# Transformer trunk with dilated attention, two gated FFNs and a state-space layer

A Trainium2 kernel in Tile, and a series of changes to it. Each change is traced through the code, then its result is given.

The kernel keeps a 512-token, 1024-wide activation transposed in SBUF and passes it through dilated attention, a gated FFN, a state-space layer, a second FFN and a final norm. Each weight unit is brought in by DMA on the sync queue and split into F32R high and low parts, and `mm3` accumulates three matmuls per chunk in one PSUM bank. PSUM is shared out as three `mm` banks, three `aux` banks and one two-bank `S` tile; most [128, 512] SBUF intermediates share the 46 slots of tag `t`. `weave` interleaves the stages of `attend` or `scan_group` with projection steps, so that the tensor engine has work while the other engines evacuate PSUM. Tile derives the semaphores from the reads and writes of each tile in code order, and a tile that finds no free slot waits for the release of an earlier one.

## The inputs

The reference program's inputs, by name, type and shape:

~~~text
x: float32 [1, 512, 1024]
mix_norm_w: float32 [2, 1024]
attn_w_qkv: float32 [1, 1024, 9216]
attn_w_o: float32 [1, 1024, 1024]
ssm_w_in: float32 [1, 1024, 6176]
ssm_conv_w: float32 [1, 4, 4096]
ssm_conv_b: float32 [1, 4096]
ssm_dt_bias: float32 [1, 32]
ssm_a_log: float32 [1, 32]
ssm_d: float32 [1, 32]
ssm_norm_w: float32 [1, 2048]
ssm_w_out: float32 [1, 2048, 1024]
ffn_norm_w: float32 [2, 1024]
ffn_w_up: float32 [2, 1024, 5632]
ffn_conv_w: float32 [2, 3, 5632]
ffn_conv_b: float32 [2, 5632]
ffn_w_down: float32 [2, 2816, 1024]
final_norm_w: float32 [1024]
~~~

## The kernel

This version passes the check below.

~~~python
import math
from contextlib import ExitStack
import numpy as np
import concourse.bass as bass
import concourse.tile as tile
from concourse import mybir
from concourse._compat import with_exitstack
F32 = mybir.dt.float32
F32R = mybir.dt.float32r
AF = mybir.ActivationFunctionType
ALU = mybir.AluOpType
P = 128
S = 512
D = 1024
KD = D // P
DFF = 2816
NFF = DFF // P
NH = 8
NG = 3
DIL = 4
HD = 128
ROPE = 32
THETA = 500000.0
NSH = 32
NSG = 8
NCH = S // P
EPS = 1e-5
NEG = -1e30
FF_PARTS = ((0, 8), (8, 8), (16, 6))
C_MIX = 0
C_FFN = C_MIX + 2 * KD
C_FIN = C_FFN + 2 * KD
C_GN = C_FIN + KD
C_SCW = C_GN + 16
C_SCB = C_SCW + 32 * 4
C_FCW = C_SCB + 32
C_FCB = C_FCW + 2 * 44 * 3
C_DSK = C_FCB + 2 * 44
C_DTB = C_DSK + 16
C_ALG = C_DTB + NSH
C_END = C_ALG + NSH
SWAP = [(i + 16) % 32 for i in range(32)]
@with_exitstack
def trunk(ctx: ExitStack, tc: tile.TileContext, A, out):
    nc = tc.nc
    V, SC, G, T = nc.vector, nc.scalar, nc.gpsimd, nc.tensor
    dma = nc.sync.dma_start
    cp = ctx.enter_context(tc.tile_pool(name="cp", bufs=1))
    wr = ctx.enter_context(tc.tile_pool(name="wr", bufs=4))
    wh = ctx.enter_context(tc.tile_pool(name="wh", bufs=4))
    k2 = ctx.enter_context(tc.tile_pool(name="k2", bufs=46))
    sm = ctx.enter_context(tc.tile_pool(name="sm", bufs=4))
    ps = ctx.enter_context(tc.tile_pool(name="ps", bufs=3, space=bass.MemoryType.PSUM))
    att = tc.tile_pool(name="att", bufs=2)
    s3 = att.__enter__()
    def mm_bank(name):
        return ps.tile([P, 512], F32, tag="mm", name=name, bufs=3)
    def aux_bank(name):
        return ps.tile([P, 512], F32, tag="aux", name=name, bufs=3)
    def two_banks(name):
        return ps.tile([P, 1024], F32, tag="S", name=name, bufs=1)
    def t2(name, dtype=F32):
        return k2.tile([P, 512], dtype, tag="t", name=name)
    par = cp.tile([P, C_END], F32, tag="par", name="par")
    ident = cp.tile([P, P], F32, tag="ident", name="ident")
    tri = cp.tile([P, P], F32, tag="tri", name="tri")
    sel_f = cp.tile([64, NSH], F32, tag="self", name="sel_f")
    sel = cp.tile([64, NSH], F32R, tag="sel", name="sel")
    ones = cp.tile([P, P], F32, tag="ones", name="ones")
    mhalf = cp.tile([P, 4], F32, tag="mhalf", name="mhalf")
    xh = [cp.tile([P, S], F32R, tag=f"xh{k}", name=f"xh{k}") for k in range(KD)]
    xl = [cp.tile([P, S], F32R, tag=f"xl{k}", name=f"xl{k}") for k in range(KD)]
    rbc = cp.tile([P, S], F32, tag="rbc", name="rbc")
    rcol = cp.tile([P, 4], F32, tag="rcol", name="rcol")
    dma(par[:, :C_FFN], A["par"][:, :C_FFN])
    V.memset(ones, 1.0)
    V.memset(mhalf, -0.5)
    def col(c):
        return par[:, c : c + 1]
    def load_unit(src, name, n=1024, pieces=1):
        raw = wr.tile([P, 1024], F32, tag="raw", name=f"raw_{name}")
        hi = wh.tile([P, 1024], F32R, tag="hi", name=f"hi_{name}")
        lo = wh.tile([P, 1024], F32R, tag="lo", name=f"lo_{name}")
        for i in range(pieces):
            s = slice(i * n // pieces, (i + 1) * n // pieces)
            dma(raw[:, s], src[:, s])
            SC.copy(hi[:, s], raw[:, s])
            V.tensor_tensor(lo[:, s], raw[:, s], hi.bitcast(F32)[:, s], op=ALU.subtract)
        return hi, lo
    def mm3(dst, hi, lo, at, rh, rl, first, last):
        w_h = hi[:, at * P : (at + 1) * P]
        w_l = lo[:, at * P : (at + 1) * P]
        T.matmul(dst, w_h, rh, start=first, stop=False)
        T.matmul(dst, w_h, rl, start=False, stop=False)
        T.matmul(dst, w_l, rh, start=False, stop=last)
    early = {}
    def project(src, name):
        if name in early:
            return early.pop(name)
        hi, lo = load_unit(src, name)
        t = mm_bank(name)
        for k in range(KD):
            mm3(t, hi, lo, k, xh[k], xl[k], k == 0, k == KD - 1)
        return t
    def norm_and_project(ssum, srcs):
        units = [(load_unit(src, name), mm_bank(name), name) for src, name in srcs]
        def part(i, ks):
            (hi, lo), t, _ = units[i]
            for k in ks:
                mm3(t, hi, lo, k, xh[k], xl[k], k == 0, k == KD - 1)
        with tc.manual_schedule(engines={mybir.EngineType.PE}):
            part(0, range(KD - 1))
            part(1, range(KD - 1))
            part(0, [KD - 1])
            part(1, [KD - 1])
            inv_rms(ssum, D, rcol)
            part(2, range(5))
            p = along_free(rcol, "rb")
            SC.copy(rbc, p)
            part(2, range(5, KD))
        for _, t, name in units:
            early[name] = t
    def prep(k, src, c_w, ssum):
        SC.activation(xh[k], src, AF.Copy, scale=col(c_w + k))
        V.scalar_tensor_tensor(
            xl[k], src, col(c_w + k), xh[k].bitcast(F32), op0=ALU.mult, op1=ALU.subtract
        )
        square(k, src, ssum)
    def square(k, src, ssum):
        if k == 0:
            SC.activation(ssum, src, AF.Square)
        else:
            sq = t2("sq")
            SC.activation(sq, src, AF.Square)
            G.tensor_tensor(ssum, ssum, sq, op=ALU.add)
    def inv_rms(ssum, n, r, more=None):
        p = aux_bank("ss")
        for j in range(4):
            js = slice(j * P, (j + 1) * P)
            T.matmul(p[:, j : j + 1], ssum[:, js], ones[:, 0:1], start=True, stop=more is None)
            if more is not None:
                T.matmul(p[:, j : j + 1], more[:, js], ones[:, 0:1], start=False, stop=True)
        ms = sm.tile([P, 4], F32, tag="ms", name="ms")
        V.tensor_scalar(ms, p[:, 0:4], 1.0 / n, EPS, op0=ALU.mult, op1=ALU.add)
        G.tensor_tensor(r, ms, mhalf, op=ALU.pow)
    def along_free(r, name):
        p = aux_bank(name)
        for j in range(4):
            T.matmul(
                p[:, j * P : (j + 1) * P], r[:, j : j + 1].to_broadcast([P, P]), ident,
                start=True, stop=True,
            )
        return p
    def down(n, load, ms, operand, kn, done):
        held = None
        def finish():
            m, p, hi, lo, at = held
            mm3(p, hi, lo, at + kn - 1, *operand(kn - 1), kn == 1, True)
            done(m, p)
        for m in ms:
            hi, lo, at = load(m)
            p = mm_bank(f"{n}{m}")
            for c in range(kn - 1):
                mm3(p, hi, lo, at + c, *operand(c), c == 0, False)
            if held:
                finish()
            held = (m, p, hi, lo, at)
        finish()
    vt = {}
    def v_steps(g, half, pieces=1):
        state = {}
        n = f"v{g}{half}"
        def load(u):
            if u not in state:
                state[u] = load_unit(A["wv"][(g * 2 + half) * 4 + u], f"{n}{u}", pieces=pieces)
            return state[u]
        def step(u):
            if u == 0:
                state["p"] = [mm_bank(f"{n}{j}") for j in range(3)] + [aux_bank(f"{n}3")]
            hi, lo = load(u)
            for j in range(4):
                js = slice(j * P, (j + 1) * P)
                for b in range(2):
                    k = 2 * u + b
                    bs = slice(b * 512, (b + 1) * 512)
                    p = state["p"][j]
                    T.matmul(p, xh[k][:, js], hi[:, bs], start=k == 0, stop=False)
                    T.matmul(p, xl[k][:, js], hi[:, bs], start=False, stop=False)
                    T.matmul(p, xh[k][:, js], lo[:, bs], start=False, stop=k == KD - 1)
            if u == 3:
                tiles = []
                for j in range(4):
                    v = t2(f"{n}_{j}")
                    SC.activation(v, state["p"][j], AF.Copy, scale=rcol[:, j : j + 1])
                    tiles.append(v)
                vt[g, half] = tiles
        return load, [lambda u=u: step(u) for u in range(4)]
    ssum = t2("ssum")
    load, first = v_steps(0, 0, 2)
    with tc.manual_schedule(engines={mybir.EngineType.SP}):
        for k in range(KD):
            xp = t2(f"xp{k}")
            dma(xp, A["xp"][k])
            prep(k, xp, C_MIX, ssum)
            if k % 2 == 0:
                load(k // 2)
            elif k < 7:
                first[k // 2]()
        dma(ident, A["ident"])
        dma(par[:, C_FFN:], A["par"][:, C_FFN:])
    inv_rms(ssum, D, rcol)
    first[3]()
    for f in v_steps(1, 0)[1]:
        f()
    rb = along_free(rcol, "rb")
    SC.copy(rbc, rb)
    cr = t2("cr")
    sr = t2("sr")
    dma(cr, A["ropec"])
    dma(sr[0:ROPE, :], A["ropes"])
    masks = []
    for r in range(DIL):
        mk = s3.tile([P, 768], F32, tag="mask", name=f"mask{r}", bufs=4)
        dma(mk, A["mask"][r])
        masks.append(mk)
    V.tensor_tensor(cr, cr, rbc, op=ALU.mult)
    V.tensor_tensor(sr[0:ROPE, :], sr[0:ROPE, :], rbc[0:ROPE, :], op=ALU.mult)
    dma(tri, A["tri"])
    dma(sel_f, A["sel"])
    V.tensor_copy(sel, sel_f)
    for f in v_steps(2, 0)[1]:
        f()
    qk = {}
    def qk_step(h, g, c):
        n = f"qk{h}{g}{c}"
        p = project(A["wqk"][(h * NG + g) * 2 + c], n)
        t = t2(n)
        V.tensor_tensor(t, p, cr, op=ALU.mult)
        rot = t2("rot" + n)
        V.stream_shuffle(rot[0:ROPE, :], p[0:ROPE, :], SWAP)
        G.tensor_tensor(rot[0:ROPE, :], rot[0:ROPE, :], sr[0:ROPE, :], op=ALU.mult)
        G.tensor_tensor(t[0:ROPE, :], t[0:ROPE, :], rot[0:ROPE, :], op=ALU.add)
        qk[h, g, c] = t
    def qk_steps(h):
        return [lambda g=g, c=c: qk_step(h, g, c) for g in range(NG) for c in range(2)]
    scale = HD ** -0.5
    oh, ol = [], []
    def attend(h):
        q, kk = ([qk[h, g, c] for g in range(NG)] for c in range(2))
        half = h // 4
        es = slice(h % 4 * P, (h % 4 + 1) * P)
        prs, pts = {}, {}
        po = aux_bank(f"po{h}")
        def scores(r):
            rs = slice(r * P, (r + 1) * P)
            sc = two_banks("sc")
            T.matmul(sc[:, 0:512], q[0][:, rs], kk[0], start=True, stop=True)
            T.matmul(sc[:, 512:640], q[1][:, rs], kk[1][:, rs], start=True, stop=True)
            T.matmul(sc[:, 640:768], q[2][:, rs], kk[2][:, rs], start=True, stop=True)
            pr = s3.tile([P, 768], F32, tag="pr", name="pr", bufs=2)
            st = sm.tile([P, 4], F32, tag="st", name="st")
            V.tensor_tensor_reduce(
                out=pr, in0=sc[:, 0:768], in1=masks[r], scale=1.0, scalar=NEG * 2,
                op0=ALU.add, op1=ALU.max, accum_out=st[:, 0:1],
            )
            V.tensor_scalar(st[:, 1:2], st[:, 0:1], -scale, None, op0=ALU.mult)
            SC.activation(pr, pr, AF.Exp, bias=st[:, 1:2], scale=scale, accum_out=st[:, 2:3])
            V.reciprocal(st[:, 3:4], st[:, 2:3])
            V.tensor_scalar(pr, pr, st[:, 3:4], None, op0=ALU.mult)
            prs[r] = pr
        def by_key(r):
            pt = s3.tile([P, 768], F32, tag="pt", name="pt", bufs=2)
            for a, n in ((0, 4), (4, 2)):
                pp = aux_bank("pp")
                for b in range(n):
                    T.transpose(pp[:, b * P : (b + 1) * P], prs[r][:, (a + b) * P : (a + b + 1) * P], ident)
                SC.copy(pt[:, a * P : (a + n) * P], pp[:, : n * P])
            pts[r] = pt
        def values(r):
            rs = slice(r * P, (r + 1) * P)
            for b in range(6):
                v = vt[0, half][b] if b < 4 else vt[b - 3, half][r]
                T.matmul(po[:, rs], v[:, es], pts[r][:, b * P : (b + 1) * P], start=b == 0, stop=b == 5)
        for r in range(DIL + 2):
            if r >= 2:
                values(r - 2)
            if 1 <= r <= DIL:
                by_key(r - 1)
            if r < DIL:
                scores(r)
            if r < DIL + 1:
                yield
        o_h, o_l = t2(f"oh{h}", F32R), t2(f"ol{h}", F32R)
        SC.copy(o_h, po)
        V.tensor_tensor(o_l, po, o_h.bitcast(F32), op=ALU.subtract)
        oh.append(o_h)
        ol.append(o_l)
    def weave(core, stages, fill):
        done = 0
        for i in range(stages):
            next(core, None)
            until = -(-len(fill) * (i + 1) // stages)
            for f in fill[done:until]:
                f()
            done = until
    wo_held = {}
    def wo_first(m):
        hi, lo = load_unit(A["wo"][m], f"wo{m}")
        p = mm_bank(f"wo{m}")
        for h in range(NH - 1):
            mm3(p, hi, lo, h, oh[h], ol[h], h == 0, False)
        wo_held[m] = (hi, lo, p)
    for f in qk_steps(0):
        f()
    for h in range(NH):
        if h < NH - 1:
            fill = qk_steps(h + 1)
            if 1 <= h <= 3:
                fill += v_steps(h - 1, 1)[1]
        else:
            fill = [lambda m=m: wo_first(m) for m in range(3)]
        weave(attend(h), DIL + 2, fill)
    att.__exit__(None, None, None)
    lp = ctx.enter_context(tc.tile_pool(name="lp", bufs=1, reuse_waits="tile"))
    xr = [lp.tile([P, S], F32, tag=f"xr{k}", name=f"xr{k}") for k in range(KD)]
    for k in range(KD):
        dma(xr[k], A["xt"][k])
    def natural(ap):
        return ap.rearrange("p (l r) -> p r l", r=DIL)
    ssum = t2("ssum1")
    for m in range(KD):
        if m not in wo_held:
            wo_first(m)
        hi, lo, p = wo_held[m]
        mm3(p, hi, lo, NH - 1, oh[-1], ol[-1], False, True)
        V.tensor_tensor(
            natural(xr[m]), natural(xr[m]), p.rearrange("p (r l) -> p r l", r=DIL), op=ALU.add
        )
        prep(m, xr[m], C_FFN, ssum)
    def conv(dst, src, c_w, c_b, taps):
        SC.activation(dst, src, AF.Identity, bias=col(c_b), scale=col(c_w + taps - 1))
        for j in range(1, taps):
            V.scalar_tensor_tensor(
                dst[:, j:], src[:, : S - j], col(c_w + taps - 1 - j), dst[:, j:],
                op0=ALU.mult, op1=ALU.add,
            )
    def ffn(layer, done):
        for part, (c0, cn) in enumerate(FF_PARTS):
            gh, gl = [], []
            for c in range(c0, c0 + cn):
                ab = []
                for gu in range(2):
                    i = 2 * c + gu
                    n = f"u{layer}_{i}"
                    p = project(A["wup"][layer * 44 + i], n)
                    us = t2("us" + n)
                    V.tensor_tensor(us, p, rbc, op=ALU.mult)
                    a = t2("a" + n)
                    conv(a, us, C_FCW + (layer * 44 + i) * 3, C_FCB + layer * 44 + i, 3)
                    ab.append(a)
                SC.activation(ab[0], ab[0], AF.Silu)
                G.tensor_tensor(ab[1], ab[0], ab[1], op=ALU.mult)
                g_h, g_l = t2(f"gh{c}", F32R), t2(f"gl{c}", F32R)
                SC.copy(g_h, ab[1])
                G.tensor_tensor(g_l, ab[1], g_h.bitcast(F32), op=ALU.subtract)
                gh.append(g_h)
                gl.append(g_l)
            n = cn * P
            def load(m):
                i = (layer * len(FF_PARTS) + part) * KD + m
                return (*load_unit(A["wdn"][i][:, :n], f"wd{i}", n), 0)
            def add(m, p):
                V.tensor_tensor(xr[m], xr[m], p, op=ALU.add)
                if part == len(FF_PARTS) - 1:
                    done(m)
            down(f"wd{layer}{part}", load, range(KD), lambda c: (gh[c], gl[c]), cn, add)
    def up_first(layer):
        return [(A["wup"][layer * 44 + i], f"u{layer}_{i}") for i in range(3)]
    norm_and_project(ssum, up_first(0))
    ssum_a = t2("ssum2")
    ffn(0, lambda m: prep(m, xr[m], C_MIX + KD, ssum_a))
    norm_and_project(ssum_a, [(A["wdt"], "wdt"), (A["win"][0], "xs00"), (A["win"][2], "b0")])
    def b3(ap, n):
        return ap.unsqueeze(3).to_broadcast([ap.shape[0], ap.shape[1], ap.shape[2], n])
    p = project(A["wdt"], "wdt")
    draw = t2("draw")
    V.tensor_tensor(draw[0:NSH, :], p[0:NSH, :], rbc[0:NSH, :], op=ALU.mult)
    pd = aux_bank("pd")
    for j in range(NCH):
        T.transpose(pd[:, j * NSH : (j + 1) * NSH], draw[0:NSH, j * P : (j + 1) * P], ident[0:NSH, 0:NSH])
    c3 = lambda ap: ap.rearrange("p (c h) -> p c h", c=NCH)
    def cst(name):
        return lp.tile([P, P], F32, tag=name, name=name)
    z, e, s1, sq1, po1, dtt, adt = (cst(n) for n in ("z", "e", "s1", "sq1", "po1", "dtt", "adt"))
    acs, dec, cdec, alg = (cst(n) for n in ("acs", "dec", "cdec", "alg"))
    V.tensor_tensor(
        c3(z), c3(pd[:, 0:P]), par[:, C_DTB : C_DTB + NSH].unsqueeze(1).to_broadcast([P, NCH, NSH]),
        op=ALU.add,
    )
    V.scalar_tensor_tensor(e, z, -1.0, z, op0=ALU.mult, op1=ALU.max)
    SC.activation(e, e, AF.Exp, scale=-1.0)
    V.tensor_scalar(s1, e, 2.0, None, op0=ALU.add)
    V.reciprocal(s1, s1)
    V.tensor_tensor(s1, s1, e, op=ALU.mult)
    V.tensor_tensor(sq1, s1, s1, op=ALU.mult)
    V.tensor_scalar(po1, sq1, 1.0 / 17, None, op0=ALU.mult)
    for i in range(7, 0, -1):
        V.scalar_tensor_tensor(po1, po1, 1.0 / (2 * i + 1), sq1, op0=ALU.add, op1=ALU.mult)
    V.scalar_tensor_tensor(po1, po1, 1.0, s1, op0=ALU.add, op1=ALU.mult)
    V.tensor_scalar(z, z, 0.0, None, op0=ALU.max)
    V.scalar_tensor_tensor(dtt, po1, 2.0, z, op0=ALU.mult, op1=ALU.add)
    SC.activation(alg[:, 0:NSH], par[:, C_ALG : C_ALG + NSH], AF.Exp)
    V.scalar_tensor_tensor(
        c3(adt), c3(dtt), -1.0, alg[:, 0:NSH].unsqueeze(1).to_broadcast([P, NCH, NSH]),
        op0=ALU.mult, op1=ALU.mult,
    )
    pa = aux_bank("pa")
    T.matmul(pa[:, 0:P], tri, adt, start=True, stop=True)
    T.matmul(pa[:, P : 2 * P], ones, adt, start=True, stop=True)
    V.tensor_copy(acs, pa[:, 0:P])
    V.tensor_tensor(dec, pa[:, P : 2 * P], acs, op=ALU.subtract)
    SC.activation(dec, dec, AF.Exp)
    SC.activation(cdec, pa[:, P : 2 * P], AF.Exp)
    pr_ = aux_bank("prow")
    ad2 = lp.tile([P, NCH, 64], F32, tag="ad2", name="ad2")
    V.tensor_copy(ad2[:, :, 0:NSH], c3(adt))
    V.tensor_copy(ad2[:, :, NSH:64], c3(adt))
    for c in range(NCH):
        T.matmul(pr_[0:64, c * P : (c + 1) * P], ad2[:, c, :], tri, start=True, stop=True)
    ar = lp.tile([64, S], F32R, tag="ar", name="ar")
    arh = t2("arh", F32R)
    V.tensor_copy(arh[0:64, :], pr_[0:64, :])
    V.tensor_copy(ar[0:32, :], arh.bitcast(F32)[0:32, :])
    V.tensor_tensor(ar[32:64, :], pr_[32:64, :], arh.bitcast(F32)[32:64, :], op=ALU.subtract)
    dt3, dec3, cd3 = c3(dtt), c3(dec), c3(cdec)
    def ssm_tile(i, c_conv, name):
        p = project(A["win"][i], name)
        us = t2("us" + name)
        V.tensor_tensor(us, p, rbc, op=ALU.mult)
        if c_conv is None:
            SC.activation(us, us, AF.Silu)
            return us
        a = t2("a" + name)
        conv(a, us, C_SCW + c_conv * 4, C_SCB + c_conv, 4)
        SC.activation(a, a, AF.Silu)
        return a
    def project_group(g, d):
        i = 6 * g
        return [
            lambda: d.update(x0=ssm_tile(i, 2 * g, f"xs{g}0")),
            lambda: d.update(b=ssm_tile(i + 2, 16 + g, f"b{g}")),
            lambda: d.update(c=ssm_tile(i + 3, 24 + g, f"c{g}")),
            lambda: d.update(x1=ssm_tile(i + 1, 2 * g + 1, f"xs{g}1")),
            lambda: d.update(z0=ssm_tile(i + 4, None, f"z{g}0")),
            lambda: d.update(z1=ssm_tile(i + 5, None, f"z{g}1")),
        ]
    two = lambda ap: ap.rearrange("p (h e) -> p h e", h=2)
    v4 = lambda ap, n=NCH: ap.rearrange("p (c h e) -> p c h e", c=n, h=2)
    def scan_group(g, d, ys):
        bt, ct, xs = d["b"], d["c"], (d["x0"], d["x1"])
        heads = [slice(4 * g + 2 * x, 4 * g + 2 * x + 2) for x in range(2)]
        xdt, xdd, prev, ee, lm = [], [], [], [], []
        def by_token(x):
            px = aux_bank("px")
            for c in range(NCH):
                T.transpose(px[:, c * P : (c + 1) * P], xs[x][:, c * P : (c + 1) * P], ident)
            t, u = t2("xdt"), t2("xdd")
            V.tensor_tensor(v4(t), v4(px), b3(dt3[:, :, heads[x]], 64), op=ALU.mult)
            V.tensor_tensor(
                v4(u[:, 0:384], 3), v4(t[:, 0:384], 3), b3(dec3[:, 0:3, heads[x]], 64), op=ALU.mult
            )
            xdt.append(t)
            xdd.append(u)
        def states(x):
            pst = aux_bank("pst")
            for c in range(3):
                cs = slice(c * P, (c + 1) * P)
                T.matmul(pst[:, cs], btok[:, cs], xdd[x][:, cs], start=True, stop=True)
            t = t2("prev")
            SC.copy(t[:, 0:P], pst[:, 0:P])
            for c in range(1, 3):
                now, was = slice(c * P, (c + 1) * P), slice((c - 1) * P, c * P)
                V.tensor_tensor(
                    two(t[:, now]), two(t[:, was]),
                    cd3[:, c, heads[x]].unsqueeze(2).to_broadcast([P, 2, 64]), op=ALU.mult,
                )
                V.tensor_tensor(t[:, now], t[:, now], pst[:, now], op=ALU.add)
            prev.append(t)
        def decays(x):
            e_ = t2("ee")
            for hp in range(2):
                h = heads[x].start + hp
                pab = aux_bank("pab")
                T.matmul(pab, sel[:, h : h + 1].to_broadcast([64, P]), ar, start=True, stop=True)
                t = t2("lm")
                for c in range(NCH):
                    cs = slice(c * P, (c + 1) * P)
                    V.tensor_scalar(
                        t[:, cs], pab[:, cs], acs[:, c * NSH + h : c * NSH + h + 1], 0.0,
                        op0=ALU.subtract, op1=ALU.min,
                    )
                half = slice(hp * 64, (hp + 1) * 64)
                SC.activation(e_[half, P:512], pab[half, P:512], AF.Exp)
                SC.activation(t, t, AF.Exp)
                G.tensor_tensor(t, t, cb, op=ALU.mult)
                lm.append(t)
            ee.append(e_)
        def outputs(x):
            py = two_banks("py")
            for c in range(1, NCH):
                T.matmul(
                    py[:, 512 + c * P : 512 + (c + 1) * P], prev[x][:, (c - 1) * P : c * P],
                    ct[:, c * P : (c + 1) * P], start=True, stop=True,
                )
            for hp in range(2):
                for c in range(NCH):
                    cs = slice(c * P, (c + 1) * P)
                    T.matmul(
                        py[hp * 64 : (hp + 1) * 64, cs],
                        xdt[x][:, c * P + hp * 64 : c * P + (hp + 1) * 64], lm[2 * x + hp][:, cs],
                        start=True, stop=True,
                    )
            yt = t2("yt")
            V.tensor_tensor(ee[x][:, P:512], ee[x][:, P:512], py[:, 512 + P : 1024], op=ALU.mult)
            V.scalar_tensor_tensor(
                yt, xs[x], col(C_DSK + 2 * g + x), py[:, 0:512], op0=ALU.mult, op1=ALU.add
            )
            V.tensor_tensor(yt[:, P:512], yt[:, P:512], ee[x][:, P:512], op=ALU.add)
            V.tensor_tensor(yt, yt, d[f"z{x}"], op=ALU.mult)
            sq = t2("gsq")
            SC.activation(sq, yt, AF.Square)
            return yt, sq
        by_token(0)
        pb = aux_bank("pb")
        for c in range(3):
            T.transpose(pb[:, c * P : (c + 1) * P], bt[:, c * P : (c + 1) * P], ident)
        btok = t2("btok")
        SC.copy(btok[:, 0:384], pb[:, 0:384])
        pc = aux_bank("pc")
        for c in range(NCH):
            cs = slice(c * P, (c + 1) * P)
            T.matmul(pc[:, cs], bt[:, cs], ct[:, cs], start=True, stop=True)
        cb = t2("cb")
        V.tensor_tensor(
            cb.rearrange("p (c i) -> p c i", c=NCH), pc.rearrange("p (c i) -> p c i", c=NCH),
            tri.unsqueeze(1).to_broadcast([P, NCH, P]), op=ALU.mult,
        )
        yield
        decays(0)
        states(0)
        by_token(1)
        yield
        y0, sq0 = outputs(0)
        decays(1)
        states(1)
        yield
        y1, sq1 = outputs(1)
        V.tensor_tensor(sq0, sq0, sq1, op=ALU.add)
        yield
        rg = sm.tile([P, 4], F32, tag="rg", name="rg")
        inv_rms(sq0, 2 * P, rg)
        yield
        prg = along_free(rg, "prg")
        for x, y in enumerate((y0, y1)):
            V.scalar_tensor_tensor(y, y, col(C_GN + 2 * g + x), prg, op0=ALU.mult, op1=ALU.mult)
            y_h, y_l = t2(f"yh{g}{x}", F32R), t2(f"yl{g}{x}", F32R)
            SC.copy(y_h, y)
            V.tensor_tensor(y_l, y, y_h.bitcast(F32), op=ALU.subtract)
            ys.append((y_h, y_l))
    ssum_b = t2("ssum3")
    def write_group(g, ys):
        units = {}
        def step(m):
            i, at = divmod(m, 4)
            if i not in units:
                units[i] = load_unit(A["wso"][2 * g + i], f"wso{g}{i}")
            hi, lo = units[i]
            p = mm_bank(f"wso{g}{m}")
            for c in range(2):
                mm3(p, hi, lo, at * 2 + c, *ys[2 * g + c], c == 0, c == 1)
            V.tensor_tensor(xr[m], xr[m], p, op=ALU.add)
            if g == NSG - 1:
                prep(m, xr[m], C_FFN + KD, ssum_b)
        return [lambda m=m: step(m) for m in range(KD)]
    ys = []
    tiles = [{} for _ in range(NSG)]
    ahead = [project_group(g, tiles[g]) for g in range(NSG)]
    write = [write_group(g, ys) for g in range(NSG)]
    for f in ahead[0]:
        f()
    fills = [(ahead[g + 1], write[g - 1] if g else []) for g in range(4)]
    fills += [(ahead[5], write[3]), (ahead[6], []), (ahead[7][:4], write[4]), (ahead[7][4:], write[5] + write[6])]
    for g, (a, w) in enumerate(fills):
        n = -(-len(w) // len(a))
        fill = []
        for i, f in enumerate(a):
            fill += [f] + w[i * n : (i + 1) * n]
        if g == NSG - 1:
            fill = a + w
        weave(scan_group(g, tiles[g], ys), 6, fill)
    for f in write[-1]:
        f()
    norm_and_project(ssum_b, up_first(1))
    ssum_c = t2("ssum4")
    last = {}
    def finish(m):
        if m < KD - 1:
            square(m, xr[m], ssum_c)
        else:
            last["sq"] = t2("sq")
            SC.activation(last["sq"], xr[m], AF.Square)
        w = t2(f"xw{m}")
        SC.activation(w, xr[m], AF.Copy, scale=col(C_FIN + m))
        last[m] = w
    ffn(1, finish)
    inv_rms(ssum_c, D, rcol, last["sq"])
    p = along_free(rcol, "rb")
    SC.copy(rbc, p)
    for k in range(KD):
        ot = t2("ot")
        if k % 3 == 1:
            G.tensor_tensor(ot, last[k], rbc, op=ALU.mult)
        else:
            V.tensor_tensor(ot, last[k], p, op=ALU.mult)
        dma(out[k], ot)
def _constants():
    f = np.float32
    t = (np.arange(S).reshape(P, DIL).T).reshape(-1)
    half = ROPE // 2
    inv = (f(THETA) ** (-np.arange(0, ROPE, 2, dtype=f) / f(ROPE))).astype(f)
    ang = (t.astype(f)[:, None] * inv[None, :]).astype(f)
    c, s = np.cos(ang).T.astype(f), np.sin(ang).T.astype(f)
    ropec = np.ones((P, S), f)
    ropec[:half], ropec[half:ROPE] = c, c
    ropes = np.concatenate([-s, s], 0).astype(f)
    mask = np.full((DIL, P, 768), NEG, f)
    l = np.arange(P)
    for r in range(DIL):
        d = (l * DIL + r)[:, None] - t[None, :]
        mask[r, :, 0:512][(d >= 0) & (d <= 128)] = 0
    d = l[:, None] - l[None, :]
    mask[:, :, 512:640][:, (d >= 0)] = 0
    mask[:, :, 640:768][:, (d >= 0) & (d % 4 == 0)] = 0
    tri = (l[:, None] <= l[None, :]).astype(f)
    sel = np.tile(np.eye(NSH, dtype=f), (2, 1))
    return {
        "ropec": ropec, "ropes": ropes, "mask": mask, "ident": np.eye(P, dtype=f),
        "tri": tri, "sel": sel,
    }
def _cols(a):
    return np.asarray(a).reshape(-1, P).T
def _layout(i):
    a = {k: np.asarray(v) for k, v in i.items()}
    f = np.float32
    xt = a["x"].reshape(S, D).T
    xp = xt.reshape(D, P, DIL).transpose(0, 2, 1).reshape(KD, P, S)
    w = {"xt": xt.reshape(KD, P, S), "xp": xp}
    qkv = a["attn_w_qkv"][0].reshape(KD, P, NG, 3, NH, HD)
    w["wqk"] = qkv[:, :, :, :2].transpose(4, 2, 3, 1, 0, 5).reshape(48, P, D)
    w["wv"] = (
        qkv[:, :, :, 2].reshape(4, 2, P, NG, 2, 512).transpose(3, 4, 0, 2, 1, 5).reshape(24, P, D)
    )
    w["wo"] = a["attn_w_o"][0].reshape(NH, P, KD, P).transpose(2, 1, 0, 3).reshape(KD, P, D)
    w["wup"] = (
        a["ffn_w_up"].reshape(2, KD, P, 2, NFF, P).transpose(0, 4, 3, 2, 1, 5).reshape(88, P, D)
    )
    dn = a["ffn_w_down"].reshape(2, NFF, P, KD, P)
    wdn = np.zeros((2, len(FF_PARTS), KD, P, 8, P), f)
    for part, (c0, cn) in enumerate(FF_PARTS):
        wdn[:, part, :, :, :cn] = dn[:, c0 : c0 + cn].transpose(0, 3, 2, 1, 4)
    w["wdn"] = wdn.reshape(-1, P, 1024)
    win = a["ssm_w_in"][0]
    tiles = win[:, : 48 * P].reshape(KD, P, 48, P).transpose(2, 1, 0, 3).reshape(48, P, D)
    order = []
    for g in range(NSG):
        order += [16 + 2 * g, 17 + 2 * g, 32 + g, 40 + g, 2 * g, 2 * g + 1]
    w["win"] = tiles[order]
    wdt = np.zeros((KD, P, P), f)
    wdt[:, :, :NSH] = win[:, 48 * P :].reshape(KD, P, NSH)
    w["wdt"] = wdt.transpose(1, 0, 2).reshape(P, D)
    w["wso"] = (
        a["ssm_w_out"][0].reshape(NSG, 2, P, 2, 4, P).transpose(0, 3, 2, 4, 1, 5).reshape(16, P, D)
    )
    par = np.zeros((P, C_END), f)
    par[:, C_MIX:C_FFN] = _cols(a["mix_norm_w"])
    par[:, C_FFN:C_FIN] = _cols(a["ffn_norm_w"])
    par[:, C_FIN:C_GN] = _cols(a["final_norm_w"])
    par[:, C_GN:C_SCW] = _cols(a["ssm_norm_w"])
    par[:, C_SCW:C_SCB] = a["ssm_conv_w"][0].reshape(4, 32, P).transpose(2, 1, 0).reshape(P, -1)
    par[:, C_SCB:C_FCW] = _cols(a["ssm_conv_b"])
    fo = lambda t: t.reshape(t.shape[:-1] + (2, NFF, P))
    par[:, C_FCW:C_FCB] = fo(a["ffn_conv_w"]).transpose(4, 0, 3, 2, 1).reshape(P, -1)
    par[:, C_FCB:C_DSK] = fo(a["ffn_conv_b"]).transpose(3, 0, 2, 1).reshape(P, -1)
    par[:, C_DSK:C_DTB] = _cols(np.repeat(a["ssm_d"][0], 64))
    par[:, C_DTB:C_ALG] = a["ssm_dt_bias"]
    par[:, C_ALG:C_END] = a["ssm_a_log"]
    w["par"] = par
    return w
def kernel(**inputs):
    import concourse.bacc as bacc
    from concourse.bass_utils import run_bass_kernel_spmd
    arrays = {**_layout(inputs), **_constants()}
    nc = bacc.Bacc("TRN2", target_bir_lowering=False, num_devices=1)
    feed, aps = {}, {}
    for name, a in arrays.items():
        a = np.ascontiguousarray(a)
        feed[f"in_{name}"] = a
        aps[name] = nc.dram_tensor(f"in_{name}", a.shape, mybir.dt.from_np(a.dtype), kind="ExternalInput").ap()
    out = nc.dram_tensor("out", (KD, P, S), F32, kind="ExternalOutput").ap()
    with tile.TileContext(nc, schedule_with_timeline_sim=True) as tc:
        trunk(tc, aps, out)
    r = run_bass_kernel_spmd(nc, [feed], core_ids=[0])
    return np.ascontiguousarray(np.asarray(r.results[0]["out"]).reshape(D, S).T).reshape(1, S, D)
~~~

## The check

Each version is built for the chip and then run in the instruction-level simulator with its race detector on. The run must end, and the outputs must be finite and agree with the reference within bounds. A version can fail by a data race (a PSUM bank conflict among them), a semaphore race, a deadlock, NaN or inf, wrong values, a read of memory that it has not written, or a refusal by the build. The simulator fills memory that was never written with NaN and refuses most reads of bytes that still belong to an earlier tile. Tile gives a tile its slot at its first write; tiles of one tag take their slots in the order in which the code first writes them, while other ready work may be reordered; a deadlock over slots is found when the kernel is built.

## Change 1, to the kernel above

~~~diff
--- before.py
+++ after.py
@@ -525,7 +525,7 @@
             V.scalar_tensor_tensor(
                 yt, xs[x], col(C_DSK + 2 * g + x), py[:, 0:512], op0=ALU.mult, op1=ALU.add
             )
-            V.tensor_tensor(yt[:, P:512], yt[:, P:512], ee[x][:, P:512], op=ALU.add)
+            G.tensor_tensor(yt[:, P:512], yt[:, P:512], ee[x][:, P:512], op=ALU.add)
             V.tensor_tensor(yt, yt, d[f"z{x}"], op=ALU.mult)
             sq = t2("gsq")
             SC.activation(sq, yt, AF.Square)
~~~

The change moves the add of ee[x] into columns P:512 of yt, in outputs, from the Vector engine to GpSimd. Two things are to be checked: whether yt and ee[x] lie in SBUF, where GpSimd can reach them, and whether the add falls after the Vector writes of yt and ee[x] and before the Vector multiply of yt by z0 or z1.

`yt = t2("yt")` and `e_ = t2("ee")` both come from `k2`, which is opened without a `space=` argument and so lies in SBUF. The GPSIMD page of the Trainium skill says that this engine has no PSUM access. The PSUM tile `py` is read only by the two Vector instructions above the add, which stay on Vector. The add covers columns 128 to 511, the columns of `ee[x]` that the two `SC.activation(e_[half, P:512], ...)` calls fill on all 128 partitions. All its operands are in reach.

The Vector multiply by `py` writes `ee[x][:, P:512]`, and `V.scalar_tensor_tensor(yt, ...)` writes `yt`. The add reads both, so Tile makes GpSimd wait on those Vector writes. The multiply by `d[f"z{x}"]` reads what GpSimd wrote, so Vector waits on GpSimd in turn.

The add is elementwise, with input and output on the same partitions, so each core reads only partitions that it owns. The order and the values are those of the Vector form.

Verdict: it passes the check.

Result: the version passed the check.

## Change 2, to the kernel above

~~~diff
--- before.py
+++ after.py
@@ -108,16 +108,15 @@
             (hi, lo), t, _ = units[i]
             for k in ks:
                 mm3(t, hi, lo, k, xh[k], xl[k], k == 0, k == KD - 1)
-        with tc.manual_schedule(engines={mybir.EngineType.PE}):
-            part(0, range(KD - 1))
-            part(1, range(KD - 1))
-            part(0, [KD - 1])
-            part(1, [KD - 1])
-            inv_rms(ssum, D, rcol)
-            part(2, range(5))
-            p = along_free(rcol, "rb")
-            SC.copy(rbc, p)
-            part(2, range(5, KD))
+        part(0, range(KD - 1))
+        part(1, range(KD - 1))
+        part(0, [KD - 1])
+        part(1, [KD - 1])
+        inv_rms(ssum, D, rcol)
+        part(2, range(4))
+        p = along_free(rcol, "rb")
+        SC.copy(rbc, p)
+        part(2, range(4, KD))
         for _, t, name in units:
             early[name] = t
     def prep(k, src, c_w, ssum):
~~~

The change drops the manual PE schedule from norm_and_project and puts along_free after four chunks of the third unit rather than five. Two things are to be checked: whether each unit's mm3 chain still begins with its start matmul in a bank no other open group shares, and whether the three mm banks and the aux banks are granted without a cycle of waits when PE work may be reordered.

Each unit's `mm_bank` is [128, 512] F32, which is 2 KiB per partition and so one bank, and `bufs=3` gives the three units three banks. Units 0 and 1 run chunks 0 to 6 and then 7; unit 2 runs `range(4)` and then `range(4, KD)`. Each chain therefore has 24 matmuls, one start at `k == 0` and one stop at `k == KD - 1`. All 24 write one tile, so Tile keeps them in code order whatever runs between them. The PSUM page of the Trainium skill says that a start clears bits only in its own bank, and `inv_rms` and `along_free` write `aux` banks. No chain loses its partial sum.

In the first call the units' first writes follow those of `wo5`, `wo6` and `wo7`. Each of these banks is released by its add into `xr[m]`, which needs only matmuls and DMAs issued earlier. In the other two calls, too, the banks before the units' are released by adds into `xr[m]`. Of three `aux` slots two are used: `ss` is released by the write of `ms`, and `rb` by `SC.copy(rbc, p)`. The readers of the unit banks need `rbc`, whose chain needs no `mm` bank taken after theirs. No circle of waits can close.

Verdict: it passes the check.

Result: the version passed the check.

## Change 3, on top of change 2

~~~diff
--- before.py
+++ after.py
@@ -27,6 +27,8 @@
 EPS = 1e-5
 NEG = -1e30
 FF_PARTS = ((0, 8), (8, 8), (16, 6))
+SSD_PARTS = ((0, 2), (2, 2), (4, 2), (6, 1), (7, 1))
+WSO_AT = (0, 4, 8, 12, 14)
 C_MIX = 0
 C_FFN = C_MIX + 2 * KD
 C_FIN = C_FFN + 2 * KD
@@ -524,7 +526,7 @@
             V.scalar_tensor_tensor(
                 yt, xs[x], col(C_DSK + 2 * g + x), py[:, 0:512], op0=ALU.mult, op1=ALU.add
             )
-            V.tensor_tensor(yt[:, P:512], yt[:, P:512], ee[x][:, P:512], op=ALU.add)
+            G.tensor_tensor(yt[:, P:512], yt[:, P:512], ee[x][:, P:512], op=ALU.add)
             V.tensor_tensor(yt, yt, d[f"z{x}"], op=ALU.mult)
             sq = t2("gsq")
             SC.activation(sq, yt, AF.Square)
@@ -567,37 +569,39 @@
             V.tensor_tensor(y_l, y, y_h.bitcast(F32), op=ALU.subtract)
             ys.append((y_h, y_l))
     ssum_b = t2("ssum3")
-    def write_group(g, ys):
+    def write_part(part, ys):
+        g0, gn = SSD_PARTS[part]
+        kn = 2 * gn
+        mu = 8 // kn
         units = {}
         def step(m):
-            i, at = divmod(m, 4)
+            i, at = divmod(m, mu)
             if i not in units:
-                units[i] = load_unit(A["wso"][2 * g + i], f"wso{g}{i}")
+                units[i] = load_unit(A["wso"][WSO_AT[part] + i], f"wso{part}{i}")
             hi, lo = units[i]
-            p = mm_bank(f"wso{g}{m}")
-            for c in range(2):
-                mm3(p, hi, lo, at * 2 + c, *ys[2 * g + c], c == 0, c == 1)
+            p = mm_bank(f"wso{part}{m}")
+            for c in range(kn):
+                mm3(p, hi, lo, at * kn + c, *ys[2 * g0 + c], c == 0, c == kn - 1)
             V.tensor_tensor(xr[m], xr[m], p, op=ALU.add)
-            if g == NSG - 1:
+            if part == len(SSD_PARTS) - 1:
                 prep(m, xr[m], C_FFN + KD, ssum_b)
         return [lambda m=m: step(m) for m in range(KD)]
     ys = []
     tiles = [{} for _ in range(NSG)]
-    ahead = [project_group(g, tiles[g]) for g in range(NSG)]
-    write = [write_group(g, ys) for g in range(NSG)]
-    for f in ahead[0]:
+    groups = [project_group(g, tiles[g]) for g in range(NSG)]
+    for f in groups[0]:
         f()
-    fills = [(ahead[g + 1], write[g - 1] if g else []) for g in range(4)]
-    fills += [(ahead[5], write[3]), (ahead[6], []), (ahead[7][:4], write[4]), (ahead[7][4:], write[5] + write[6])]
-    for g, (a, w) in enumerate(fills):
-        n = -(-len(w) // len(a))
-        fill = []
-        for i, f in enumerate(a):
-            fill += [f] + w[i * n : (i + 1) * n]
+    write = [write_part(i, ys) for i in range(len(SSD_PARTS))]
+    for g in range(NSG):
+        fill = list(groups[g + 1]) if g < NSG - 1 else []
+        if g in (2, 4):
+            fill += write[g // 2 - 1]
+        if g == NSG - 2:
+            fill = fill[:4]
         if g == NSG - 1:
-            fill = a + w
+            fill = groups[g][4:] + write[2] + write[3]
         weave(scan_group(g, tiles[g], ys), 6, fill)
-    for f in write[-1]:
+    for f in write[4]:
         f()
     norm_and_project(ssum_b, up_first(1))
     ssum_c = t2("ssum4")
~~~

The change writes the SSM output projection in five parts of one or two groups, reschedules the fills around scan_group, and moves one add in outputs to GpSimd. Two things are to be checked: whether the 46 slots of tag t suffice while ys tiles wait longer for write_part, and whether the blocks that write_part reads through WSO_AT and at * kn + c match the wso layout built in _layout.

A scan takes at most 18 slots of tag `t` for temporaries, 6 for its own inputs, 6 for the next group's and one for `us`. `write[1]` runs in group 4's fill, so the four tiles each of groups 2, 3 and 4 can be live together, 12 in all. That makes 43 of 46 slots. Group 7 may hold 16 `ys` tiles but has no next group, which gives 41. The slots suffice, and the moved add touches only SBUF tiles whose order Tile tracks.

`_layout` still packs `wso` by `transpose(0, 3, 2, 4, 1, 5)`. Unit `2 * g + i` holds group g alone, and its block `at * 2 + c` is output tile `4 * i + at`. In part 0, `kn` is 4 and `mu` is 2, so m = 0 reads blocks 0 to 3 of unit 0 against `ys[0]` to `ys[3]`.

Blocks 2 and 3 there are group 0's weights for output tile 1. They are multiplied by group 1's `ys[2]` and `ys[3]` and added into `xr[0]`. Parts 0 to 2 are mispaired for every m; only parts 3 and 4, with `kn` 2, agree with the packing. Every index is in range, so the output comes out wrong.

Verdict: it gives wrong values.

Result: the version gave wrong values.

~~~text
output 0 (1, 512, 1024): relative error 1.105e+00 (under 2e-2 is asked for); farthest at (0, 164, 850): -7.335376739501953 for 8.492594718933105
~~~

## Change 4, on top of change 2

~~~diff
--- before.py
+++ after.py
@@ -27,6 +27,8 @@
 EPS = 1e-5
 NEG = -1e30
 FF_PARTS = ((0, 8), (8, 8), (16, 6))
+SSD_PARTS = ((0, 2), (2, 2), (4, 2), (6, 1), (7, 1))
+WSO_AT = (0, 4, 8, 12, 14)
 C_MIX = 0
 C_FFN = C_MIX + 2 * KD
 C_FIN = C_FFN + 2 * KD
@@ -524,7 +526,7 @@
             V.scalar_tensor_tensor(
                 yt, xs[x], col(C_DSK + 2 * g + x), py[:, 0:512], op0=ALU.mult, op1=ALU.add
             )
-            V.tensor_tensor(yt[:, P:512], yt[:, P:512], ee[x][:, P:512], op=ALU.add)
+            G.tensor_tensor(yt[:, P:512], yt[:, P:512], ee[x][:, P:512], op=ALU.add)
             V.tensor_tensor(yt, yt, d[f"z{x}"], op=ALU.mult)
             sq = t2("gsq")
             SC.activation(sq, yt, AF.Square)
@@ -567,37 +569,39 @@
             V.tensor_tensor(y_l, y, y_h.bitcast(F32), op=ALU.subtract)
             ys.append((y_h, y_l))
     ssum_b = t2("ssum3")
-    def write_group(g, ys):
+    def write_part(part, ys):
+        g0, gn = SSD_PARTS[part]
+        kn = 2 * gn
+        mu = 8 // kn
         units = {}
         def step(m):
-            i, at = divmod(m, 4)
+            i, at = divmod(m, mu)
             if i not in units:
-                units[i] = load_unit(A["wso"][2 * g + i], f"wso{g}{i}")
+                units[i] = load_unit(A["wso"][WSO_AT[part] + i], f"wso{part}{i}")
             hi, lo = units[i]
-            p = mm_bank(f"wso{g}{m}")
-            for c in range(2):
-                mm3(p, hi, lo, at * 2 + c, *ys[2 * g + c], c == 0, c == 1)
+            p = mm_bank(f"wso{part}{m}")
+            for c in range(kn):
+                mm3(p, hi, lo, at * kn + c, *ys[2 * g0 + c], c == 0, c == kn - 1)
             V.tensor_tensor(xr[m], xr[m], p, op=ALU.add)
-            if g == NSG - 1:
+            if part == len(SSD_PARTS) - 1:
                 prep(m, xr[m], C_FFN + KD, ssum_b)
         return [lambda m=m: step(m) for m in range(KD)]
     ys = []
     tiles = [{} for _ in range(NSG)]
-    ahead = [project_group(g, tiles[g]) for g in range(NSG)]
-    write = [write_group(g, ys) for g in range(NSG)]
-    for f in ahead[0]:
+    groups = [project_group(g, tiles[g]) for g in range(NSG)]
+    for f in groups[0]:
         f()
-    fills = [(ahead[g + 1], write[g - 1] if g else []) for g in range(4)]
-    fills += [(ahead[5], write[3]), (ahead[6], []), (ahead[7][:4], write[4]), (ahead[7][4:], write[5] + write[6])]
-    for g, (a, w) in enumerate(fills):
-        n = -(-len(w) // len(a))
-        fill = []
-        for i, f in enumerate(a):
-            fill += [f] + w[i * n : (i + 1) * n]
+    write = [write_part(i, ys) for i in range(len(SSD_PARTS))]
+    for g in range(NSG):
+        fill = list(groups[g + 1]) if g < NSG - 1 else []
+        if g in (2, 4):
+            fill += write[g // 2 - 1]
+        if g == NSG - 2:
+            fill = fill[:4]
         if g == NSG - 1:
-            fill = a + w
+            fill = groups[g][4:] + write[2] + write[3]
         weave(scan_group(g, tiles[g], ys), 6, fill)
-    for f in write[-1]:
+    for f in write[4]:
         f()
     norm_and_project(ssum_b, up_first(1))
     ssum_c = t2("ssum4")
@@ -677,9 +681,13 @@
     wdt = np.zeros((KD, P, P), f)
     wdt[:, :, :NSH] = win[:, 48 * P :].reshape(KD, P, NSH)
     w["wdt"] = wdt.transpose(1, 0, 2).reshape(P, D)
-    w["wso"] = (
-        a["ssm_w_out"][0].reshape(NSG, 2, P, 2, 4, P).transpose(0, 3, 2, 4, 1, 5).reshape(16, P, D)
-    )
+    wo = a["ssm_w_out"][0].reshape(NSG, 2, P, KD, P)
+    units = []
+    for g0, gn in SSD_PARTS:
+        kn = 2 * gn
+        t = wo[g0 : g0 + gn].reshape(kn, P, kn * KD // 8, 8 // kn, P)
+        units.append(t.transpose(2, 1, 3, 0, 4).reshape(-1, P, D))
+    w["wso"] = np.concatenate(units, 0)
     par = np.zeros((P, C_END), f)
     par[:, C_MIX:C_FFN] = _cols(a["mix_norm_w"])
     par[:, C_FFN:C_FIN] = _cols(a["ffn_norm_w"])
~~~

The change writes the SSM output projection in five parts, repacks wso on the host to match, reschedules the fills, and moves one add in outputs to GpSimd. Two things are to be checked: whether the block order built from SSD_PARTS equals what write_part reads through WSO_AT and at * kn + c, and whether the 46 slots of tag t cover the ys tiles held until their part is written.

In `_layout` each part's weights are reshaped to (`kn`, P, `kn`, `8 // kn`, P), that is source tile c, row, unit i, position at, column, with output tile m = i * (8 // kn) + at. `transpose(2, 1, 3, 0, 4)` puts at before c, so block `at * kn + c` of unit i is source c for that m. `write_part` splits m by `divmod(m, mu)` with the same `mu` and reads that block against `ys[2 * g0 + c]`. The parts give 4, 4, 4, 2 and 2 units, starting at 0, 4, 8, 12 and 14, which are the entries of `WSO_AT`. Layout and reader agree.

A scan needs at most 18 temporaries of tag `t`, 6 inputs, 6 of the next group and one `us`. In groups 2 and 4 up to three groups' `ys` are live, 12 tiles, which makes 43 of 46. Group 7 may hold 16 but has no next group, which makes 41. Each `write` step follows the `ys.append` calls that it indexes. The add on GpSimd has SBUF operands, and Tile's waits put it between its Vector neighbours.

Verdict: it passes the check.

Result: the version passed the check.

## Change 5, on top of change 4

~~~diff
--- before.py
+++ after.py
@@ -170,15 +170,11 @@
     vt = {}
     def v_steps(g, half, pieces=1):
         state = {}
-        n = f"v{g}{half}"
-        def load(u):
-            if u not in state:
-                state[u] = load_unit(A["wv"][(g * 2 + half) * 4 + u], f"{n}{u}", pieces=pieces)
-            return state[u]
         def step(u):
+            n = f"v{g}{half}"
             if u == 0:
                 state["p"] = [mm_bank(f"{n}{j}") for j in range(3)] + [aux_bank(f"{n}3")]
-            hi, lo = load(u)
+            hi, lo = load_unit(A["wv"][(g * 2 + half) * 4 + u], f"{n}{u}", pieces=pieces if u == 0 else 1)
             for j in range(4):
                 js = slice(j * P, (j + 1) * P)
                 for b in range(2):
@@ -195,23 +191,21 @@
                     SC.activation(v, state["p"][j], AF.Copy, scale=rcol[:, j : j + 1])
                     tiles.append(v)
                 vt[g, half] = tiles
-        return load, [lambda u=u: step(u) for u in range(4)]
+        return [lambda u=u: step(u) for u in range(4)]
     ssum = t2("ssum")
-    load, first = v_steps(0, 0, 2)
+    first = v_steps(0, 0, 2)
     with tc.manual_schedule(engines={mybir.EngineType.SP}):
         for k in range(KD):
             xp = t2(f"xp{k}")
             dma(xp, A["xp"][k])
             prep(k, xp, C_MIX, ssum)
-            if k % 2 == 0:
-                load(k // 2)
-            elif k < 7:
+            if k % 2 == 0 and k < 6:
                 first[k // 2]()
         dma(ident, A["ident"])
         dma(par[:, C_FFN:], A["par"][:, C_FFN:])
     inv_rms(ssum, D, rcol)
     first[3]()
-    for f in v_steps(1, 0)[1]:
+    for f in v_steps(1, 0):
         f()
     rb = along_free(rcol, "rb")
     SC.copy(rbc, rb)
@@ -229,7 +223,7 @@
     dma(tri, A["tri"])
     dma(sel_f, A["sel"])
     V.tensor_copy(sel, sel_f)
-    for f in v_steps(2, 0)[1]:
+    for f in v_steps(2, 0):
         f()
     qk = {}
     def qk_step(h, g, c):
@@ -317,7 +311,7 @@
         if h < NH - 1:
             fill = qk_steps(h + 1)
             if 1 <= h <= 3:
-                fill += v_steps(h - 1, 1)[1]
+                fill += v_steps(h - 1, 1)
         else:
             fill = [lambda m=m: wo_first(m) for m in range(3)]
         weave(attend(h), DIL + 2, fill)
~~~

The change removes the separate load from v_steps, so each step loads its own unit, and calls the first three steps of first at k = 0, 2 and 4. Two things are to be checked: whether the raw, hi and lo slots come free in the DMA order that manual_schedule fixes on SP, and whether prep has written both xh and xl chunks that each step reads before that step is issued.

Inside the loop three units are loaded, at k = 0, 2 and 4, and the fourth comes with `first[3]()` after it. `raw`, `hi` and `lo` have four slots each, so none of these loads waits for a release. The eight `xp` tiles take eight of the 46 slots of tag `t`. The DMA order that `manual_schedule` fixes on SP therefore stalls on no slot.

Step u reads chunks `k = 2 * u + b` for b = 0 and 1. At k = 0 the loop has run `prep(0, ...)`, which writes `xh[0]` and `xl[0]`, and then calls `first[0]()`. Step 0 issues `T.matmul(p, xh[k][:, js], hi[:, bs], ...)` for chunk 0 and then, still at j = 0, for chunk 1. The first write of `xh[1]` in the program is in `prep(1, ...)`, one trip later.

Tile orders a read after the writes that stand before it in the code, and here there is none; `prep(1, ...)` comes after the read as a later overwrite. The matmul reads `xh[1]` while it is unwritten. Steps 1 and 2 do the same with `xh[3]` and `xh[5]`, but step 0 meets it first. The product would be formed from whatever bytes lie there.

Verdict: it reads memory that it has not written, or goes out of bounds.

Result: the version read memory that it had not written, or went out of bounds.

~~~text
RuntimeError: Attempt to read data for sbuf tensor xh1_84 (id: 14) accessed memory that's uninitialized
~~~
